# A change to a kernel

A Trainium2 kernel in raw Bass. Each change is traced through the code before it is run; then its result is given, and at the end why.

## The inputs

From the reference program:

~~~python
D_MODEL = 1024
BATCH = 1
SEQ = 1024
DEPTH = 1
DEC_BATCH = 8
DEC_SEQ = 8
PAST_LEN = 2048
PAGE_SIZE = 128
D_ATTN = D_MODEL // 2
D_CONV = D_MODEL - D_ATTN
HEAD_DIM = 64
N_HEADS = D_ATTN // HEAD_DIM
N_KV_HEADS = 2
KV_DIM = N_KV_HEADS * HEAD_DIM
WINDOW = 128
BLOCK = 128
CONV_WIDTH = 31
CONV_GROUPS = 8
MEM_LEN = 256
MEM_HEADS = 4
MEM_HEAD_DIM = D_MODEL // MEM_HEADS
N_GROUPS = 4
EXPERTS_PER_GROUP = 8
N_EXPERTS = N_GROUPS * EXPERTS_PER_GROUP
TOP_K = 2
D_EXPERT = D_MODEL // 4
D_IN = D_ATTN + 2 * KV_DIM + 2 * D_CONV
EPS = 1e-6
NEG_INF = -1e30
kernel_name = 'hymba_swa_conformer_hmoe_step'
~~~

The reference program's inputs, by name, type and shape:

~~~text
x_prompt: float32 [1, 1024, 1024]
x_sample: float32 [8, 8, 1024]
cache_swa_k: float32 [1, 8, 128, 2, 64]
cache_swa_v: float32 [1, 8, 128, 2, 64]
state_conv: float32 [1, 8, 30, 512]
cache_mem_k: float32 [1, 8, 256, 4, 256]
cache_mem_v: float32 [1, 8, 256, 4, 256]
mem_prompt: float32 [1, 256, 1024]
norm_mix_g: float32 [1, 1024]
w_in: float32 [1, 1024, 1792]
q_norm_g: float32 [1, 64]
k_norm_g: float32 [1, 64]
attn_sinks: float32 [1, 8]
conv_dw_w: float32 [1, 31, 512]
conv_dw_b: float32 [1, 512]
conv_ln_g: float32 [1, 512]
conv_ln_b: float32 [1, 512]
w_out: float32 [1, 1024, 1024]
norm_xa_g: float32 [1, 1024]
norm_mem_g: float32 [1, 1024]
w_mq: float32 [1, 1024, 1024]
w_mk: float32 [1, 1024, 1024]
w_mv: float32 [1, 1024, 1024]
mq_norm_g: float32 [1, 256]
mk_norm_g: float32 [1, 256]
w_mo: float32 [1, 1024, 1024]
norm_ffn_g: float32 [1, 1024]
w_router_group: float32 [1, 1024, 4]
b_router_group: float32 [1, 4]
w_router_expert: float32 [1, 1024, 32]
b_router_expert: float32 [1, 32]
w_exp_gate: float32 [1, 32, 1024, 256]
w_exp_up: float32 [1, 32, 1024, 256]
w_exp_down: float32 [1, 32, 256, 1024]
~~~

## The kernel

This version passes the check below. Parts that the changes do not touch are left out, as marked.

~~~python
import numpy as np
import concourse.bass as bass
from concourse import mybir
from contextlib import ExitStack
D = 1024
DC = D // 128
SEQ, DEC_B, DEC_T = 1024, 8, 8
NS = DEC_B * DEC_T
NTOK = SEQ + NS
HEADS, HD, KVH = 8, 64, 2
CONV, TAPS = 512, 31
CC = CONV // 128
PAST = TAPS - 1
DIN = 512 + 2 * 128 + 2 * CONV
MEM, MH, MHD = 256, 4, 256
NG, EPG = 4, 8
NE, FE = 32, 256
NT = 9
# ... lines 19 to 36 left out
def shape_constants():
# ... lines 38 to 48 left out
    dn = tq[:, None] - (t % DEC_T)[None, :]
    rows = []
# ... lines 51 to 69 left out
def rows_of(s):
    return NS if s == 0 else 128
def build(nc, i, o):
# ... lines 73 to 78 left out
    with ctx:
# ... lines 80 to 83 left out
        W = sb("W", 38912)
        RIN, ROUT, RMQ, RMO = 0, 14336, 22528, 30720
        G = sb("G", 12800)
        cst = sb("cst", 256)
        ident, meanw = cst[:, 0:128], cst[:, 128:256]
        cvec = sb("cvec", 48)
# ... lines 90 to 96 left out
        WR = sb("WR", DC * 36)
# ... lines 98 to 103 left out
        st = sb("st", 96)
        def view(base, off, *dims):
            n = int(np.prod(dims))
            v = base[:, off:off + n]
            if len(dims) == 2:
                return v.rearrange("p (a b) -> p a b", a=dims[0])
            if len(dims) == 3:
                return v.rearrange("p (a b c) -> p a b c", a=dims[0], b=dims[1])
            if len(dims) == 4:
                return v.rearrange("p (a b c d) -> p a b c d", a=dims[0], b=dims[1], c=dims[2])
            return v
# ... lines 115 to 122 left out
        XR = [view(G, 4096 + 1024 * r, D) for r in range(4)]
        Z = view(G, 8192, D)
        HT = view(G, 9216, DC, 128)
        QN = view(G, 10240, 512)
        QT = view(G, 10752, 4, 128)
        KT = [view(G, 11264 + 128 * r, 128) for r in range(3)]
        VV = [view(G, 11648 + 128 * r, 128) for r in range(3)]
        KN = view(G, 12032, 128)
        TMP = view(G, 12160, 512)
        LND = view(G, 12672, 128)
        S = view(W, RMO, HEADS, 256)
# ... lines 134 to 137 left out
        UT = [view(W, RMO + 5120 + 640 * r, CC, 160) for r in range(2)]
        UTS = view(W, RMO + 5120, CC, DEC_B, PAST + DEC_T)
# ... lines 140 to 142 left out
        JUNK = view(W, RMO, D)
# ... lines 144 to 155 left out
        SS = view(W, RMO, KVH, 2, 256)[:, :, :, 0:192]
# ... lines 157 to 161 left out
        Z3 = view(W, ROUT + 3072, D)
# ... lines 163 to 182 left out
        down8, T_TOP, T_KEY, T_OG, T_SEL, T_O = tt(8), tt(4), tt(EPG), tt(NG), tt(EPG), tt(2, EPG)
# ... lines 184 to 191 left out
        R_T9, R_PG, R_E2, R_EG = rt(NT), rt(NT), rt(NT), rt(NT, NG)
# ... lines 193 to 195 left out
        R_GE, R_PM = rt(PASSES + 1, 2 * NT), rt(PASSES, 2 * NT)
        assert _r[0] <= 4096
# ... lines 198 to 204 stand in the diff
        YB = [view(W, ROUT + 4096 + 1024 * r, D) for r in range(2)]
        EB = [view(W, ROUT + 6144 + 256 * r, FE) for r in range(2)]
        AB = [view(W, ROUT + 6656 + 256 * r, FE) for r in range(2)]
        AT = [view(W, ROUT + 7168 + 256 * r, 2, 128) for r in range(2)]
        XS = [view(G, a, D) for a in (0, 1024, 2048, 3072, 8192)] + [XR[s % 4] for s in range(5, NT)]
        CY = [view(W, a + 1024 * r, D) for a in (12288, 28672, 36864) for r in range(2)]
        B = [ctx.enter_context(nc.psum_tensor(f"bank{k}", [128, 512], f32)) for k in range(8)]
        x1_d = nc.dram_tensor("x1_scratch", [NTOK, D], f32).ap()
        x2_d = nc.dram_tensor("x2_scratch", [NTOK, D], f32).ap()
        z3_d = nc.dram_tensor("z3_scratch", [NTOK, D], f32).ap()
        y_d = [nc.dram_tensor(f"y_scratch{g}", [PER_PASS * 128 + (OVER * 128 if g == PASSES - 1 else 0), D], f32).ap() for g in range(PASSES)]
        xs_flat = i["x_sample"].rearrange("b t d -> (b t) d")
        xp_flat = i["x_prompt"].rearrange("b t d -> (b t) d")
        def tok_rows(t, s):
# ... lines 219 to 226 stand in the diff
            moved_out vec_tdone vec_ready mhalf_ready mean_eps
            x_sq x_rs z_ready zt_done ht_ready
            mk_done mv_done mk_sq mk_ssq mk_rs mk_normed mkn_ready mv_ready mkt_done mktA_ready mktD_ready mem_out
            pq_done pub_done qn_ready kn_ready v_ready kvu_out
            ub_sig u_ready qT_done uT_done kT_done qT_ready uT_ready kT_ready
            skt_done skt_ready qp2_zero qp2_ready sst_done sst_ready
            sc_done s_ready nm_ready s_exp p_ready ptA_done ptD_done ptA_ready ptD_ready pvA_done pvD_done otA_ready ot2D_ready
# ... lines 234 to 239 left out
        AFTER, ALIAS = {}, {}
# ... lines 241 to 301 left out
        x_in, x1_in, x1_out, x2_out = ring("x_in", 4), ring("x1_in", 4), ring("x1_out", 4), ring("x2_out", 4)
# ... lines 303 to 317 left out
        def load_expert(eng, e, u, landed):
            if isinstance(e, int):
                g, up, dn = i["w_exp_gate"][0, e], i["w_exp_up"][0, e], i["w_exp_down"][0, e]
# ... lines 321 to 329 stand in the diff
            return dst, src
        def gather_ot(g):
            src = B[7 - g][:, 0:256].rearrange("p (e h q) -> p e h q", e=2, h=MH)
            return OT2.rearrange("p (h e) t -> p e h t", e=2)[:, :, :, 32 * g:32 * g + 32], src
        def load_rows(eng, dst, src, landed):
            rows = src.rearrange("(c p) n -> p c n", p=128)
            for c in range(0, DC, 2):
                eng.dma_start(dst[:, c:c + 2, :], rows[:, c:c + 2, :]).then_inc(landed, 16)
        block = ctx.enter_context(nc.Block())
        @block.sync
        def _(sp):
            kc = i["consts"]
            sp.dma_start(cst[:, :], kc[:, 0:256]).then_inc(M["c_in"], 16)
            sp.dma_start(STAGE[V_MEM:V_MEM + 8, :], i["norm_mem_g"][0].rearrange("(c p) -> c p", p=128)).then_inc(M["memg_in"], 16)
            mem = i["mem_prompt"][0]
            sp.dma_start(XR[0], mem[0:128, :]).then_inc(x_in[0], 16)
            wk, wv = (i[n][0].rearrange("(c p) n -> p c n", p=128) for n in ("w_mk", "w_mv"))
            for c in range(4):
# ... lines 348 to 354 stand in the diff
            for half in range(2):
# ... lines 356 to 361 stand in the diff
            for c in range(4):
                sp.dma_start(w_mv[:, 2 * c:2 * c + 2, :], wv[:, 2 * c:2 * c + 2, :]).then_inc(wmv_in[c // 2], 16)
            for s in range(2):
# ... lines 365 to 372 stand in the diff
            for g in range(2):
                sp.dma_start(SST[0:4 * PAST, g, :], i["state_conv"][0, 4 * g:4 * g + 4].rearrange("b t c -> (b t) c")).then_inc(M["skv_in"], 16)
# ... lines 375 to 388 left out
            for it in range(NT + 2):
                s1, s3 = it, it - 2
                if s3 >= 0:
                    sp.wait_ge(M["x1_ready"], 2 * s3 + 2)
                    k = (s3 + 2) % 4
                    sp.dma_start(tok_rows(x1_d, s3), XR[k][0:rows_of(s3), :]).then_inc(x1_out[k], 16)
                if 2 <= it + 2 < NT:
# ... lines 396 to 398 left out
                    else:
                        sp.wait_ge(M["z_ready"], it + 1)
                    sp.dma_start(XR[k], x_rows(it + 2)).then_inc(x_in[k], 16)
                if s1 == 0:
                    sp.wait_ge(M["kn_ready"], 1)
                    sp.wait_ge(M["v_ready"], 1)
                    sp.wait_ge(M["u_ready"], 1)
                    for b in range(DEC_B):
                        rows = slice(b * DEC_T, (b + 1) * DEC_T)
                        sp.dma_start(o["swa_k_s"][0, b, 128 - DEC_T:128].rearrange("t h d -> t (h d)"), KN[rows, :]).then_inc(M["kvu_out"], 16)
                        sp.dma_start(o["swa_v_s"][0, b, 128 - DEC_T:128].rearrange("t h d -> t (h d)"), VV[0][rows, :]).then_inc(M["kvu_out"], 16)
                        sp.dma_start(o["conv_s"][0, b, PAST - DEC_T:PAST], U[rows, :]).then_inc(M["kvu_out"], 16)
                if s1 == NT - 1:
                    sp.wait_ge(M["kn_ready"], NT)
                    sp.wait_ge(M["v_ready"], NT)
                    sp.wait_ge(M["u_ready"], NT)
                    sp.dma_start(o["swa_k_p"][0, 0].rearrange("t h d -> t (h d)"), KN).then_inc(M["kvu_out"], 16)
                    sp.dma_start(o["swa_v_p"][0, 0].rearrange("t h d -> t (h d)"), VV[(NT - 1) % 3]).then_inc(M["kvu_out"], 16)
# ... lines 417 to 504 left out
            sp.wait_ge(M["mem_out"], 64)
        @block.gpsimd
        def _(pool):
# ... lines 508 to 510 left out
            def rsqrt(src, dst, rs_sem, mul):
                pool.tensor_scalar(dst, src, mul, EPS, ALU.mult, ALU.add).then_inc(M["mean_eps"], 1)
# ... lines 513 to 516 left out
            def norm_x(n, rows):
                pool.wait_ge(M["x_sq"], n + 1)
                rsqrt(st[0:rows, n % 2:n % 2 + 1], st[0:rows, 2 + n % 2:3 + n % 2], "x_rs", 1.0 / D)
            norm_x(0, 128)
            pool.wait_ge(M["mk_ssq"], 1)
            rsqrt(st[:, 4:8], st[:, 8:12], "mk_rs", 1.0 / MHD)
            norm_x(1, 128)
            pool.wait_ge(M["mk_ssq"], 2)
            rsqrt(st[:, 4:8], st[:, 8:12], "mk_rs", 1.0 / MHD)
            norm_x(2, rows_of(0))
            norm_x(3, rows_of(1))
            for it in range(NT + 2):
# ... lines 529 to 532 left out
                    rsqrt(st[0:n, 90:91], st[0:n, 91:92], "ln_rs", 1.0)
                if s1 < NT:
# ... lines 535 to 541 stand in the diff
            pool.wait_ge(M["wo_done"], 2 * NT)
            pool.memset(PTP, 0.0).then_inc(M["ptp_zero"], 1)
            for it in range(NT + 2):
                s1, s2, s3 = it, it - 1, it - 2
                if s3 >= 0:
                    n = rows_of(s3)
                    pool.wait_ge(M["z3_sq"], AFTER["z3_sq"] + s3 + 1)
                    rsqrt(st[0:n, 40:41], st[0:n, 41:42], "z3_rs", 1.0 / D)
# ... lines 550 to 553 left out
                if s1 + 1 < NT:
                    norm_x(s1 + NT + 3, rows_of(s1 + 1))
            def gather(col, landed, buf):
                pool.indirect_dma_start(out=buf, out_offset=None, in_=z3_d,
                                        in_offset=bass.IndirectOffsetOnAxis(ap=col, axis=0),
                                        bounds_check=NTOK - 1, oob_is_err=False).then_inc(landed, 16)
# ... lines 560 to 599 left out
        def _(pe):
# ... lines 601 to 616 left out
            def ln_variance(s3):
                n3 = rows_of(s3)
# ... lines 619 to 622 left out
            def ln_spread(s3):
                n3 = rows_of(s3)
# ... lines 625 to 667 left out
            for it in range(NT + 2):
                s1, s2, s3 = it, it - 1, it - 2
                if s1 < NT:
                    n1 = rows_of(s1)
# ... lines 672 to 677 left out
                if 0 <= s2 < NT:
# ... lines 679 to 700 left out
                    if s2 == 0:
                        for b in range(DEC_B):
                            rows, at = slice(32 * (b % 4), 32 * (b % 4) + 32), 256 * (b // 4)
# ... lines 704 to 719 left out
                if 0 <= s3:
                    n3 = rows_of(s3)
# ... lines 722 to 761 left out
                if 0 <= s2 < NT:
# ... lines 763 to 770 left out
                    for k, kt in enumerate(kts):
# ... lines 772 to 775 left out
                        for h in range(2 if s2 == 0 else 4):
                            src = SS[:, 0, h, keys] if s2 == 0 else S[:, h, keys]
                            mm = pe.transpose(B[4 * k][0:nk, h * 128:(h + 1) * 128], src, ident)
                        mm.then_inc(M["ptA_done"], 1)
                        for h in range(2 if s2 == 0 else 4):
                            src = SS[:, 1, h, keys] if s2 == 0 else S[:, 4 + h, keys]
# ... lines 782 to 842 left out
            for it in range(NT + 3):
                s1, s2, s3, s4 = it, it - 1, it - 2, it - 3
                if s1 < NT:
                    n1 = rows_of(s1)
# ... lines 847 to 943 left out
                if 0 <= s3 < NT:
                    n3 = rows_of(s3)
                    pe.wait_ge(M["z3_ready"], AFTER["z3_ready"] + s3 + 1)
# ... lines 947 to 963 left out
                if 0 <= s3 < NT:
                    pe.wait_ge(M["h3_ready"], AFTER["h3_ready"] + 2 * s3 + 2)
                    pe.wait_ge(M["wr_in"], 32)
                    wr = view(WR, 0, DC, 36)
# ... lines 968 to 978 left out
            def turn_rows(n, u, rows_in, count, banks=(0, 1)):
                pe.wait_ge(rows_in, count)
                for half in range(2):
                    for c in range(4):
                        k = 4 * half + c
                        mm = pe.transpose(B[half][:, c * 128:(c + 1) * 128], ZG[u][:, k * 128:(k + 1) * 128], ident)
# ... lines 985 to 991 stand in the diff
                    for c in range(2):
                        mm = pe.matmul(B[6 + half][:, :], AT[par][:, c, :], WD[u][:, c, 512 * half:512 * half + 512], start=(c == 0), stop=(c == 1))
# ... lines 994 to 1050 left out
                    pe.wait_ge(M["over_yD"], AFTER["over_yD"] + n)
        @block.scalar
# ... lines 1053 to 1060 stand in the diff
                for half in range(2):
                    act.wait_ge(M["mk_done"], 2 * m + half + 1)
                    if half == 0:
                        act.wait_ge(M["zt_done"], 2 * m + 2)
                    act.activation(Z[:, 512 * half:512 * half + 512], B[2 + half][:, :], ACT.Square).then_inc(M["mk_sq"], 1)
                if m == 0:
                    act.wait_ge(M["vec_tdone"], 2)
                    act.activation(cvec[:, 8:NV], B[6][:, 8:NV], ACT.Copy).then_inc(M["vec_ready"], 1)
                    act.activation(view(dwT, 0, CC, TAPS), B[6][:, 64:192].rearrange("p (c t) -> p c t", c=CC)[:, :, 0:TAPS], ACT.Copy).then_inc(M["vec_ready"], 1)
                act.wait_ge(x_in[m + 1], 16)
                act.wait_ge(M["x_sq"], m + 1)
                sum_sq(m + 1, 128 if m == 0 else rows_of(0), XR[m + 1])
                for half in range(2):
                    act.wait_ge(M["mv_done"], 2 * m + half + 1)
                    act.activation(MV[:, m, 512 * half:512 * half + 512], B[4 + half][:, :], ACT.Copy).then_inc(M["mv_ready"], 1)
                act.wait_ge(M["mkt_done"], 2 * m + 1)
                act.activation(MKT[:, 0:4, m * 128:(m + 1) * 128], B[6][:, :].rearrange("p (c t) -> p c t", c=4), ACT.Copy).then_inc(M["mktA_ready"], 1)
                act.wait_ge(M["mkn_ready"], m + 1)
# ... lines 1079 to 1084 stand in the diff
                s1, s2, s3 = it, it - 1, it - 2
                if 0 <= s2 < NT:
                    n2 = rows_of(s2)
                    act.wait_ge(M["kT_done"], s2 + 1)
                    if s2 >= 2:
                        act.wait_ge(M["sc_done"], 4 * (s2 - 1))
                    act.activation(KT[s2 % 3][:, 0:n2], B[3][:, 256:256 + n2], ACT.Copy).then_inc(M["kT_ready"], 1)
# ... lines 1092 to 1094 left out
                    src = B[6][:, :].rearrange("p (j t) -> p j t", j=4)[:, :, 0:n2]
                    if s2 == 0:
                        act.activation(QTS.rearrange("p b j t -> p j b t"), src.rearrange("p j (b t) -> p j b t", t=DEC_T), ACT.Copy, scale=cvec[:, V_GQ:V_GQ + 1]).then_inc(M["qT_ready"], 1)
                    else:
                        act.activation(QT, src, ACT.Copy, scale=cvec[:, V_GQ:V_GQ + 1]).then_inc(M["qT_ready"], 1)
                    act.wait_ge(M["uT_done"], s2 + 1)
                    src = B[7][:, :].rearrange("p (c t) -> p c t", c=CC)
                    if s2 == 0:
                        act.activation(UTS[:, :, :, PAST:PAST + DEC_T], src[:, :, 0:n2].rearrange("p c (b t) -> p c b t", t=DEC_T), ACT.Copy).then_inc(M["uT_ready"], 1)
                    else:
                        act.wait_ge(M["conv_tap"], CC * TAPS * max(s2 - 1, 1))
                        act.wait_ge(M["halo"], s2)
                        act.activation(UT[s2 % 2][:, :, PAST:PAST + 128], src, ACT.Copy).then_inc(M["uT_ready"], 1)
                    act.wait_ge(M["nm_ready"], s2 + 1)
                    c0, c1 = key_range(s2)
                    for h in range(4 if s2 == 0 else HEADS):
                        sh = SS[:, h // 2, h % 2, :] if s2 == 0 else S[:, h, c0:c1]
                        act.activation(sh, sh, ACT.Exp, bias=st[:, 50 + h:51 + h], scale=SCALE,
                                       accum_out=st[:, 58 + h:59 + h]).then_inc(M["s_exp"], 2 if s2 == 0 else 1)
                    nh = 4 if s2 == 0 else HEADS
                    act.activation(st[:, 74:74 + nh], st[:, 66:66 + nh], ACT.Exp).then_inc(M["s_exp"], 1)
                if 0 <= s3:
                    n3 = rows_of(s3)
                    act.wait_ge(M["xc_ready"], s3 + 1)
                    act.activation(TMP[:, 0:CC * n3], Y[s3].rearrange("p c t -> p (c t)"), ACT.Square).then_inc(M["ln_sq"], 1)
                if 0 <= s2 < NT:
                    act.wait_ge(M["den_ready"], AFTER["den_ready"] + s2 + 1)
                    for h in range(nh):
                        sh = SS[:, h // 2, h % 2, :] if s2 == 0 else S[:, h, c0:c1]
                        a = act.activation(sh, sh, ACT.Copy, scale=st[:, 82 + h:83 + h])
                    a.then_inc(M["p_ready"], 1)
                if 0 <= s3:
                    act.wait_ge(M["ln_scaled"], AFTER["ln_scaled"] + s3 + 1)
                    for c in range(CC):
                        act.activation(Y[s3][:, c, :], Y[s3][:, c, :], ACT.Identity, bias=cvec[:, V_LNB + c:V_LNB + c + 1],
                                       scale=cvec[:, V_LNG + c:V_LNG + c + 1]).then_inc(M["v_act"], 1)
# ... lines 1131 to 1136 stand in the diff
                    if s1 >= 1:
                        act.wait_ge(M["uT_done"], s1)
                    if s1 == 1:
                        act.wait_ge(M["kvu_out"], 16 * 3 * DEC_B)
                    act.activation(U[0:n1, :], B[4][0:n1, :], ACT.Sigmoid).then_inc(M["ub_sig"], 1)
                    if s1 == 0:
                        for half in range(2):
                            act.wait_ge(M["skt_done"], half + 1)
                            act.activation(SKT[:, 4 * half:4 * half + 4, :], B[6 + half][:, :].rearrange("p (b t) -> p b t", b=4), ACT.Copy).then_inc(M["skt_ready"], 1)
# ... lines 1146 to 1153 left out
                if 0 <= s2 < NT:
# ... lines 1155 to 1157 left out
                    for k, kt in enumerate(kts):
                        nk = n2 if s2 == 0 and kt else 128
                        act.wait_ge(M["ptA_done"], seen + k + 1)
                        if k == 0 and s2 >= 1:
                            act.wait_ge(M["pvD_done"], s2)
                        if s2 == 0:
                            act.activation(pt[0:nk, kt, 0, :], B[4 * k][0:nk, 0:256], ACT.Copy).then_inc(M["ptA_ready"], 1)
                        else:
                            act.activation(pt[:, kt, 0:4, :], B[4 * k][:, :].rearrange("p (h t) -> p h t", h=4), ACT.Copy).then_inc(M["ptA_ready"], 1)
                    if len(kts) == 2:
                        act.wait_ge(M["ptD_done"], seen + 2)
                        if s2 == 0:
# ... lines 1170 to 1200 stand in the diff
                    if s2 >= 1:
                        act.wait_ge(M["wo_done"], 2 * s2)
                        act.activation(OT, B[6][:, :].rearrange("p (j t) -> p j t", j=4), ACT.Copy).then_inc(M["otA_ready"], 1)
                    else:
                        act.activation(OT[:, :, 0:NS].rearrange("p j (b t) -> p b j t", t=DEC_T),
                                       B[6][:, 0:4 * NS].rearrange("p (b j t) -> p b j t", b=DEC_B, j=4), ACT.Copy).then_inc(M["otA_ready"], 1)
                if it == NT + 1:
                    act.wait_ge(x1_in[0], 16)
                    act.wait_ge(M["ptD_done"], 2 * NT - 1)
                    sum_sq(NT + 2, rows_of(0), XR[0])
            for it in range(NT + 2):
                s1, s2, s3 = it, it - 1, it - 2
                if 0 <= s3:
                    n3 = rows_of(s3)
                    act.wait_ge(M["x2_ready"], AFTER["x2_ready"] + 2 * s3 + 2)
                    act.activation(SQ2[0:n3, :], XR[s3 % 4][0:n3, :], ACT.Square, accum_out=st[0:n3, 40:41]).then_inc(M["z3_sq"], 1)
                if s2 == 0:
                    for b in range(DEC_B):
                        for mt in range(2):
# ... lines 1220 to 1222 left out
                            act.activation(MKTB[b % 2][:, 0:4, mt * 128:(mt + 1) * 128], B[4 if mt == 0 else 0][:, :].rearrange("p (c t) -> p c t", c=4), ACT.Copy).then_inc(M["mkbA_ready"], 1)
                if 0 <= s2 < NT:
# ... lines 1225 to 1228 left out
                    if s2 == 0:
                        for g in range(2):
                            act.activation(S2S[:, g, :], B[2][:, 256 * g:256 * g + 256], ACT.Exp, bias=st[:, 50 + g:51 + g], scale=MSCALE,
                                           accum_out=st[:, 58 + g:59 + g]).then_inc(M["s2_exp"], 2)
                    for h in range(MH if s2 else 0):
                        act.activation(S2[0:n2, h, :], B[2 + h // 2][0:n2, 256 * (h % 2):256 * (h % 2) + 256], ACT.Exp, bias=st[0:n2, 50 + h:51 + h], scale=MSCALE,
                                       accum_out=st[0:n2, 58 + h:59 + h]).then_inc(M["s2_exp"], 1)
# ... lines 1236 to 1238 left out
                    if s2 == 0:
                        act.wait_ge(M["ptp_zero"], 1)
                        for b in range(4):
                            dst, src = spread_pt(0, b)
# ... lines 1243 to 1245 left out
                        dst, src = gather_ot(0)
                        act.activation(dst, src, ACT.Copy).then_inc(M["ot2A_ready"], 1)
                    else:
                        act.activation(PT2[:, 0, :, 0:n2], B[0][:, :].rearrange("p (h t) -> p h t", h=4)[:, :, 0:n2], ACT.Copy).then_inc(M["pt2A_ready"], 1)
# ... lines 1250 to 1252 left out
                if s1 < NT:
                    n1 = rows_of(s1)
# ... lines 1255 to 1258 left out
                if s1 + 1 < NT:
                    nxt = s1 + 1
# ... lines 1261 to 1264 left out
                    act.activation(SQ2[0:rows_of(nxt), :], XR[nxt % 4][0:rows_of(nxt), :], ACT.Square,
                                   accum_out=st[0:rows_of(nxt), (nxt + NT + 2) % 2:(nxt + NT + 2) % 2 + 1]).then_inc(M["x_sq"], 1)
# ... lines 1267 to 1292 left out
        def _(dve):
# ... lines 1294 to 1300 left out
            def norm_z(n, rows, src):
                dve.wait_ge(M["x_rs"], n + 1)
                if n >= 1:
                    dve.wait_ge(M["zt_done"], 2 * n)
                dve.tensor_scalar(Z[0:rows, :], src[0:rows, :], st[0:rows, 2 + n % 2:3 + n % 2], None, ALU.mult).then_inc(M["z_ready"], 1)
            def take_hT(n, rows, v, banks=(1, 0)):
                for half in range(2):
                    dve.wait_ge(M["zt_done"], 2 * n + half + 1)
                    src = B[banks[half]][:, :].rearrange("p (c t) -> p c t", c=4)[:, :, 0:rows]
                    dve.tensor_tensor(HT[:, 4 * half:4 * half + 4, 0:rows], src, gain(v + 4 * half, 4, rows), ALU.mult).then_inc(M["ht_ready"], 1)
            link(dve.memset(LG[:, :], 0.0))
            dve.wait_ge(x_in[0], 16)
            norm_z(0, 128, XR[0])
            for m in range(2):
# ... lines 1315 to 1328 left out
                if m:
                    dve.wait_ge(M["mkt_done"], 2)
                    dve.wait_ge(M["mem_out"], 32)
# ... lines 1332 to 1339 left out
                dve.tensor_tensor(MK_N, MK_N, bc(GMK, MH, 1), ALU.mult).then_inc(M["mkn_ready"], 1)
                dve.wait_ge(M["mkt_done"], 2 * m + 2)
                dve.tensor_copy(MKT[:, 4:8, m * 128:(m + 1) * 128], B[7][:, :].rearrange("p (c t) -> p c t", c=4)).then_inc(M["mktD_ready"], 1)
            def conv_taps(s, k0, k1):
                n = rows_of(s)
                base = CC * TAPS * s
                for k in range(k0, k1):
                    tap, c = k // CC, k % CC
                    w = dwT[:, c * TAPS + tap:c * TAPS + tap + 1]
                    if s == 0:
                        src = UTS[:, c, :, tap:tap + DEC_T]
                        y = Y[s][:, c, :].rearrange("p (b t) -> p b t", t=DEC_T)
                    else:
                        src = UT[s % 2][:, c, tap:tap + 128]
                        y = Y[s][:, c, :]
                    if tap == 0:
                        dve.tensor_scalar(y, src, w, cvec[:, V_DWB + c:V_DWB + c + 1], ALU.mult, ALU.add).then_inc(M["conv_tap"], 1)
# ... lines 1357 to 1363 stand in the diff
                    n1 = rows_of(s1)
                    if s1 >= 1:
                        dve.wait_ge(M["pua_done"], AFTER["pua_done"] + s1)
# ... lines 1367 to 1374 stand in the diff
                if 1 <= s3:
                    conv_taps(s3, CUTS[5], CC * TAPS)
                if 0 <= s2 < NT:
                    if s2 == 0:
                        dve.wait_ge(M["skv_in"], 80)
                        link(dve.tensor_tensor(JSINK, sink_bc[:, :].rearrange("p (k j) -> p k j", k=KVH), bc(JROW, KVH, 1), ALU.mult))
                        link(dve.tensor_reduce(sink_r[:, 0:KVH], JSINK, X, ALU.add))
                        link(dve.tensor_scalar(sink_r[:, KVH:2 * KVH], sink_r[:, 0:KVH], 1.0 / SCALE, None, ALU.mult))
                        dve.wait_ge(M["mem_out"], 64)
                    if s2 == 1:
                        dve.wait_ge(M["dist_in"], 16)
                    dve.wait_ge(M["x_sq"], min(s2 + 4, NT + 2))
                    if s2 == 0:
                        for kv in range(KVH):
# ... lines 1389 to 1409 left out
                if 0 <= s3:
                    n3 = rows_of(s3)
                    dve.wait_ge(M["ln1_done"], s3 + 1)
                    dve.tensor_tensor(Y[s3], Y[s3], bc(B[7][:, 0:n3], CC, 1), ALU.subtract).then_inc(M["xc_ready"], 1)
# ... lines 1414 to 1424 left out
                if 0 <= s3:
                    dve.wait_ge(M["ln2_done"], s3 + 1)
                    dve.tensor_copy(st[0:n3, 90:91], B[7][0:n3, 128:129]).then_inc(M["lnr_ready"], 1)
                if 0 <= s2 < NT:
                    conv_taps(s2, CUTS[0], CUTS[1])
                if 0 <= s3:
                    dve.wait_ge(M["ln_rs"], s3 + 1)
                    dve.tensor_scalar(LND[0:n3, 0:n3], ident[0:n3, 0:n3], st[0:n3, 91:92], float(CONV), ALU.mult, ALU.mult).then_inc(M["ln_diag"], 1)
                if 0 <= s2 < NT:
                    conv_taps(s2, CUTS[1], CUTS[2])
                if 0 <= s3:
# ... lines 1436 to 1442 stand in the diff
                    if s3 >= 1:
                        dve.wait_ge(M["wo_done"], 2 * s3)
                    dve.wait_ge(M["v_act"], CC * (s3 + 1))
                    dve.tensor_tensor(CT[:, :, 0:n3], Y[s3], tmp.rearrange("p (c t) -> p c t", c=CC), ALU.mult).then_inc(M["ct_ready"], 1)
                if 0 <= s2 < NT:
                    dve.wait_ge(M["ptD_done"], seen + 1)
                    if s2 >= 1:
                        dve.wait_ge(M["pvD_done"], s2)
# ... lines 1451 to 1453 left out
                        dve.tensor_copy(pt[:, kts[0], 4:8, :], B[1][:, :].rearrange("p (h t) -> p h t", h=4)).then_inc(M["ptD_ready"], 1)
                if s1 < NT:
# ... lines 1456 to 1464 stand in the diff
                    if s1:
                        dve.wait_ge(M["qT_done"], s1)
                    for kv in range(2):
                        a = dve.tensor_tensor(qdst[:, kv], B[2][0:n1, 256 * kv:256 * kv + 256].rearrange("p (j d) -> p j d", j=4),
                                              bc(st[0:n1, 22 + 4 * kv:26 + 4 * kv], HD, 2), ALU.mult)
                    a.then_inc(M["qn_ready"], 1)
# ... lines 1471 to 1478 stand in the diff
                        dve.wait_ge(M["wo_done"], 2 * s3 + half + 1)
                        cols = slice(512 * half, 512 * half + 512)
                        dve.tensor_tensor(xr[0:n3, cols], B[half][0:n3, :], xr[0:n3, cols], ALU.add).then_inc(M["x1_ready"], 1)
                if 0 <= s2 < NT:
                    if s2 + 1 < NT:
                        dve.wait_ge(M["conv_tap"], CC * TAPS * max(s2, 1))
# ... lines 1485 to 1543 left out
            for it in range(NT + 3):
                s1, s2, s3, s4 = it, it - 1, it - 2, it - 3
                if s1 < NT:
                    n1 = rows_of(s1)
# ... lines 1548 to 1570 left out
                if 0 <= s3 < NT:
                    n3 = rows_of(s3)
                    dve.wait_ge(M["z3_rs"], AFTER["z3_rs"] + s3 + 1)
# ... lines 1574 to 1580 stand in the diff
                        link(dve.tensor_reduce(st[:, 42:44], B[2][:, :].rearrange("p (g m) -> p g m", g=2), X, ALU.max))
                        dve.tensor_scalar(st[:, 50:52], st[:, 42:44], -MSCALE, None, ALU.mult).then_inc(M["nm2_ready"], 1)
# ... lines 1583 to 1587 left out
                        for b in range(4):
                            dst, src = spread_pt(1, b)
                            a = dve.tensor_copy(dst, src)
# ... lines 1591 to 1594 left out
                        dst, src = gather_ot(1)
                        dve.tensor_copy(dst, src).then_inc(M["ot2D_ready"], 1)
# ... lines 1597 to 1618 left out
                if 0 <= s3 < NT:
                    for half in range(2):
# ... lines 1621 to 1623 left out
                        src = B[half][:, :].rearrange("p (c t) -> p c t", c=4)[:, :, 0:n3]
                        dve.tensor_tensor(H3[:, 4 * half:4 * half + 4, 0:n3], src, gain(V_FFN + 4 * half, 4, n3), ALU.mult).then_inc(M["h3_ready"], 1)
# ... lines 1626 to 1710 left out
            def route_rest(n):
# ... lines 1712 to 1715 left out
                elif n == 2:
                    route_over(0, NT)
                elif n == 3:
                    route_over(NT, 2 * NT)
                elif n == 4:
                    route_eids()
                elif n == OVER_AT:
# ... lines 1723 to 1727 left out
            def take_rows(banks, buf, done, count, ready):
                for half in range(2):
# ... lines 1730 to 1736 stand in the diff
                at = 2 * NT * g + k * NT + s
                dve.wait_ge(cy_in[q % CRING], 16 * (q // CRING + 1))
# ... lines 1739 to 1800 left out
~~~

## The check

Each version is built for the chip and then run in the instruction-level simulator with its race detector on. The run must end, and the outputs must be finite and agree with the reference within bounds. A version can fail by a data race, a semaphore race, a deadlock, NaN or inf, wrong values, a read of memory that it has not written, or a refusal by the build. The simulator fills memory that was never written with NaN and refuses most reads of bytes that still belong to an earlier tile.

## Change 1, to the kernel above

~~~diff
--- before.py
+++ after.py
@@ -198,7 +198,7 @@
         RRO, RQO = view(G, 9216, 2 * NT, 128), view(G, 11520, 2 * NT, OVER)
         gm = dwT[:, 0:PASSES * 2 * NT]
         SLOT = [0, 6144, RMQ, RMO]
-        WGU = [view(W, a, DC, 2 * FE) for a in SLOT]
+        WGU = [view(W, a, 2, DC, FE) for a in SLOT]
         WD = [view(W, a + 4096, 2, D) for a in SLOT]
         ZG = [view(W, ROUT + 1024 * r, D) for r in range(2)]
         HG = [view(W, ROUT + 2048 + 1024 * r, DC, 128) for r in range(2)]
@@ -219,8 +219,8 @@
             return t[SEQ:NTOK, :] if s == 0 else t[(s - 1) * 128:s * 128, :]
         def x_rows(s):
             return xs_flat if s == 0 else xp_flat[(s - 1) * 128:s * 128, :]
-        V_MEM, V_MIX, V_XA, V_FFN, V_DWB, V_LNG, V_LNB, V_GQ, V_MQ = 0, 8, 16, 24, 32, 36, 40, 44, 45
-        NV = 47
+        V_MEM, V_MIX, V_XA, V_DWB, V_LNG, V_LNB, V_GQ, V_MQ, V_FFN = 0, 8, 16, 24, 28, 32, 36, 37, 39
+        NV = 39
         def ring(name, n):
             return [sem(f"{name}{r}") for r in range(n)]
         M = {n: sem(n) for n in """c_in memg_in small_in bc_in win_in wout_in wmq_in wmo_in dist_in wr_in skv_in rconst_in
@@ -321,9 +321,11 @@
             else:
                 g, up, dn = (i[n][0, bass.ds(e, 1)].rearrange("o a b -> (o a) b")
                              for n in ("w_exp_gate", "w_exp_up", "w_exp_down"))
-            eng.dma_start(WGU[u][:, :, 0:FE], g.rearrange("(c p) n -> p c n", p=128)).then_inc(landed, 16)
-            eng.dma_start(WGU[u][:, :, FE:2 * FE], up.rearrange("(c p) n -> p c n", p=128)).then_inc(landed, 16)
-            eng.dma_start(WD[u], dn.rearrange("(c p) n -> p c n", p=128)).then_inc(landed, 16)
+            eng.dma_start(WGU[u][:, 0], g.rearrange("(p c) n -> p c n", c=DC)).then_inc(landed, 16)
+            eng.dma_start(WGU[u][:, 1], up.rearrange("(p c) n -> p c n", c=DC)).then_inc(landed, 16)
+            eng.dma_start(WD[u], dn.rearrange("(p c) n -> p c n", c=2)).then_inc(landed, 16)
+        def by_row(rows, c):
+            return rows.rearrange("p (c f) -> p f c", c=c)
         def spread_pt(mt, b):
             dst = PTP[:, 2 * mt:2 * mt + 2, b, :].rearrange("p g (h q) -> p g h q", h=MH)[:, :, :, DEC_T * b:DEC_T * b + DEC_T]
             src = B[mt][:, 0:256].rearrange("p (g h q) -> p g h q", g=2, h=MH)[:, :, :, DEC_T * b:DEC_T * b + DEC_T]
@@ -348,7 +350,7 @@
                 sp.dma_start(w_mk[:, 2 * c:2 * c + 2, :], wk[:, 2 * c:2 * c + 2, :]).then_inc(wmk_in[c], 16)
             sp.dma_start(XR[1], mem[128:256, :]).then_inc(x_in[1], 16)
             r = V_MIX
-            for name, n in (("norm_mix_g", 8), ("norm_xa_g", 8), ("norm_ffn_g", 8),
+            for name, n in (("norm_mix_g", 8), ("norm_xa_g", 8),
                             ("conv_dw_b", 4), ("conv_ln_g", 4), ("conv_ln_b", 4)):
                 sp.dma_start(STAGE[r:r + n, :], i[name][0].rearrange("(c p) -> c p", p=128)).then_inc(M["small_in"], 16)
                 r += n
@@ -356,6 +358,7 @@
                 sp.dma_start(STAGE[V_GQ:V_GQ + 1, 64 * half:64 * half + 64], i["q_norm_g"]).then_inc(M["small_in"], 16)
             sp.dma_start(STAGE[V_MQ:V_MQ + 2, :], i["mq_norm_g"][0].rearrange("(c p) -> c p", p=128)).then_inc(M["small_in"], 16)
             sp.dma_start(DWS[0:TAPS, :], i["conv_dw_w"][0]).then_inc(M["small_in"], 16)
+            sp.dma_start(cvec[:, V_FFN:V_FFN + DC], i["norm_ffn_g"][0].rearrange("(p c) -> p c", c=DC)).then_inc(M["small_in"], 16)
             for dst, name, n in ((GMK, "mk_norm_g", MHD), (gk_bc[:, :], "k_norm_g", HD), (sink_bc[:, :], "attn_sinks", HEADS),
                                  (br_bc[:, 0:NG], "b_router_group", NG), (br_bc[:, NG:36], "b_router_expert", NE)):
                 sp.dma_start(dst, i[name].to_broadcast([128, n])).then_inc(M["bc_in"], 16)
@@ -365,8 +368,8 @@
                 sp.dma_start(XR[s + 2][0:rows_of(s), :], x_rows(s)).then_inc(x_in[s + 2], 16)
             load_rows(sp, w_in, i["w_in"][0], M["win_in"])
             wr = view(WR, 0, DC, 36)
-            sp.dma_start(wr[:, :, 0:NG], i["w_router_group"][0].rearrange("(c p) n -> p c n", p=128)).then_inc(M["wr_in"], 16)
-            sp.dma_start(wr[:, :, NG:36], i["w_router_expert"][0].rearrange("(c p) n -> p c n", p=128)).then_inc(M["wr_in"], 16)
+            sp.dma_start(wr[:, :, 0:NG], i["w_router_group"][0].rearrange("(p c) n -> p c n", c=DC)).then_inc(M["wr_in"], 16)
+            sp.dma_start(wr[:, :, NG:36], i["w_router_expert"][0].rearrange("(p c) n -> p c n", c=DC)).then_inc(M["wr_in"], 16)
             sp.wait_ge(M["mk_done"], 4)
             sp.dma_start(SK, i["cache_swa_k"][0].rearrange("b s h d -> s b (h d)")).then_inc(M["skv_in"], 16)
             sp.dma_start(SV, i["cache_swa_v"][0].rearrange("b s h d -> s b (h d)")).then_inc(M["skv_in"], 16)
@@ -535,7 +538,9 @@
                     n = rows_of(s1)
                     pool.wait_ge(M["qk_ssq"], AFTER["qk_ssq"] + 2 * s1 + 2)
                     rsqrt(st[0:n, 12:22], st[0:n, 22:32], "qk_rs", 1.0 / HD)
-                if 0 < s1 and s1 + 1 < NT:
+                if s1 == 0:
+                    norm_x(4, rows_of(2))
+                elif s1 >= 2 and s1 + 1 < NT:
                     norm_x(s1 + 3, rows_of(s1 + 1))
             norm_x(NT + 2, rows_of(0))
             pool.memset(QP2, 0.0).then_inc(M["qp2_zero"], 1)
@@ -985,7 +990,7 @@
                     yield mm
             def gate_up(u, par):
                 for c in range(DC):
-                    mm = pe.matmul(B[2 + par][:, :], HG[par][:, c, :], WGU[u][:, c, :], start=(c == 0), stop=(c == DC - 1))
+                    mm = pe.matmul(B[2 + par][:, :], HG[par][:, c, :], WGU[u][:, :, c, :], start=(c == 0), stop=(c == DC - 1))
                 return mm
             def down(u, par):
                 for half in range(2):
@@ -1053,8 +1058,8 @@
         def _(act):
             act.wait_ge(M["vec_tdone"], 1)
             act.activation(cvec[:, 0:8], B[6][:, 0:8], ACT.Copy).then_inc(M["vec_ready"], 1)
-            def sum_sq(n, rows, src):
-                act.activation(JUNK[0:rows, :], src[0:rows, :], ACT.Square, accum_out=st[0:rows, n % 2:n % 2 + 1]).then_inc(M["x_sq"], 1)
+            def sum_sq(n, rows, src, junk=JUNK):
+                act.activation(junk[0:rows, :], src[0:rows, :], ACT.Square, accum_out=st[0:rows, n % 2:n % 2 + 1]).then_inc(M["x_sq"], 1)
             act.wait_ge(x_in[0], 16)
             sum_sq(0, 128, XR[0])
             for m in range(2):
@@ -1079,6 +1084,24 @@
                 act.dma_start(o["mem_k"][0, 0, m * 128:(m + 1) * 128].rearrange("t h d -> t (h d)"), MK_N.rearrange("p h d -> p (h d)")).then_inc(M["mem_out"], 16)
                 act.wait_ge(M["mv_ready"], 2 * m + 2)
                 act.dma_start(o["mem_v"][0, 0, m * 128:(m + 1) * 128].rearrange("t h d -> t (h d)"), MV[:, m, :]).then_inc(M["mem_out"], 16)
+            def squares(s1):
+                n1 = rows_of(s1)
+                if s1:
+                    act.wait_ge(M["qk_rs"], AFTER["qk_rs"] + s1)
+                act.wait_ge(M["pkv_done"], AFTER["pkv_done"] + s1 + 1)
+                if s1 >= 1:
+                    act.wait_ge(M["kT_done"], s1)
+                for h in range(KVH):
+                    a = act.activation(KN[0:n1, HD * h:HD * h + HD], B[3][0:n1, HD * h:HD * h + HD], ACT.Square, accum_out=st[0:n1, 20 + h:21 + h])
+                a.then_inc(M["qk_ssq"], 1)
+                if s1 >= 3:
+                    act.wait_ge(M["pvA_done"], s1 - 1)
+                    act.wait_ge(M["pvD_done"], s1 - 1)
+                act.activation(VV[s1 % 3][0:n1, :], B[3][0:n1, 128:256], ACT.Copy).then_inc(M["v_ready"], 1)
+                act.wait_ge(M["pq_done"], s1 + 1)
+                for h in range(HEADS):
+                    a = act.activation(QN[0:n1, HD * h:HD * h + HD], B[2][0:n1, HD * h:HD * h + HD], ACT.Square, accum_out=st[0:n1, 12 + h:13 + h])
+                a.then_inc(M["qk_ssq"], 1)
             act.wait_ge(x_in[3], 16)
             sum_sq(3, rows_of(1), XR[3])
             for it in range(NT + 2):
@@ -1131,6 +1154,8 @@
                     act.wait_ge(M["v_act"], CC * (s3 + 1))
                     act.wait_ge(M["ln2_done"], s3 + 1)
                     act.activation(TMP[:, 0:CC * n3], Y[s3].rearrange("p c t -> p (c t)"), ACT.Sigmoid).then_inc(M["ln_sig"], 1)
+                if s1 == 0:
+                    squares(0)
                 if s1 < NT:
                     n1 = rows_of(s1)
                     act.wait_ge(M["pub_done"], s1 + 1)
@@ -1170,31 +1195,20 @@
                             act.activation(pt[0:n2, 1, 1, :], B[6][0:n2, 0:256], ACT.Copy).then_inc(M["ptA_ready"], 1)
                         else:
                             act.activation(pt[:, 1, 4:8, :], B[6][:, :].rearrange("p (h t) -> p h t", h=4), ACT.Copy).then_inc(M["ptA_ready"], 1)
-                if s1 < NT:
-                    if s1:
-                        act.wait_ge(M["qk_rs"], AFTER["qk_rs"] + s1)
-                    act.wait_ge(M["pkv_done"], AFTER["pkv_done"] + s1 + 1)
-                    if s1 >= 1:
-                        act.wait_ge(M["kT_done"], s1)
-                    for h in range(KVH):
-                        a = act.activation(KN[0:n1, HD * h:HD * h + HD], B[3][0:n1, HD * h:HD * h + HD], ACT.Square, accum_out=st[0:n1, 20 + h:21 + h])
-                    a.then_inc(M["qk_ssq"], 1)
-                    if s1 >= 3:
-                        act.wait_ge(M["pvA_done"], s1 - 1)
-                        act.wait_ge(M["pvD_done"], s1 - 1)
-                    act.activation(VV[s1 % 3][0:n1, :], B[3][0:n1, 128:256], ACT.Copy).then_inc(M["v_ready"], 1)
-                    act.wait_ge(M["pq_done"], s1 + 1)
-                    for h in range(HEADS):
-                        a = act.activation(QN[0:n1, HD * h:HD * h + HD], B[2][0:n1, HD * h:HD * h + HD], ACT.Square, accum_out=st[0:n1, 12 + h:13 + h])
-                    a.then_inc(M["qk_ssq"], 1)
+                if 1 <= s1 < NT:
+                    squares(s1)
                 if s1 < NT:
                     nxt = s1 + 1
-                    if s2 >= 0:
+                    if s2 >= 1:
                         act.wait_ge(M["ptD_done"], seen + len(kts))
-                    if 0 < s1 and nxt < NT:
+                    if s1 == 0:
+                        act.wait_ge(M["z_ready"], 3)
+                        act.wait_ge(M["mem_out"], 64)
+                        act.wait_ge(x_in[0], 32)
+                        sum_sq(4, rows_of(2), XR[0], view(W, RMO + 1024, D))
+                    elif s1 >= 2 and nxt < NT:
                         act.wait_ge(x_in[(nxt + 2) % 4], 16 * ((nxt + 2) // 4 + 1))
-                        src = XR[(nxt + 2) % 4]
-                        sum_sq(nxt + 2, rows_of(nxt), src)
+                        sum_sq(nxt + 2, rows_of(nxt), XR[(nxt + 2) % 4])
                 if 0 <= s2 < NT:
                     act.wait_ge(M["pvA_done"], s2 + 1)
                     act.wait_ge(M["pvD_done"], s2 + 1)
@@ -1357,7 +1371,7 @@
                     else:
                         dve.wait_ge(M["conv_tap"], base + k - CC + 1)
                         dve.scalar_tensor_tensor(y, src, w, y, ALU.mult, ALU.add).then_inc(M["conv_tap"], 1)
-            CUTS = [28, 40, 60, 68, 80, 116]
+            CUTS = [28, 40, 60, 68, 92, 116]
             for it in range(NT + 2):
                 s1, s2, s3 = it, it - 1, it - 2
                 if s1 < NT:
@@ -1367,8 +1381,8 @@
                     else:
                         dve.wait_ge(M["mv_done"], 4)
                     take_hT(s1 + 2, n1, V_MIX, (5, 4) if s1 else (1, 0))
-                    if s1 == 0:
-                        norm_z(3, rows_of(1), XR[3])
+                    if s1 <= 1:
+                        norm_z(s1 + 3, rows_of(s1 + 1), XR[(s1 + 3) % 4])
                 if 0 <= s2 < NT:
                     n2 = rows_of(s2)
                     c0, c1 = key_range(s2)
@@ -1436,7 +1450,7 @@
                     dve.wait_ge(M["ln3_done"], s3 + 1)
                     dve.tensor_tensor(Y[s3], Y[s3], bc(B[7][:, 256:256 + n3], CC, 1), ALU.mult).then_inc(M["ln_scaled"], 1)
                 if 0 <= s2 < NT:
-                    conv_taps(s2, CUTS[2], CUTS[3])
+                    conv_taps(s2, CUTS[2], CUTS[3] if s2 else CC * TAPS)
                 if 0 <= s3:
                     tmp = TMP[:, 0:CC * n3]
                     dve.wait_ge(M["ln_sig"], s3 + 1)
@@ -1456,9 +1470,9 @@
                     dve.wait_ge(M["ub_sig"], s1 + 1)
                     dve.wait_ge(M["pua_done"], AFTER["pua_done"] + s1 + 1)
                     dve.tensor_tensor(U[0:n1, :], B[5][0:n1, :], U[0:n1, :], ALU.mult).then_inc(M["u_ready"], 1)
-                    if 0 <= s2 < NT:
+                    if 1 <= s2 < NT:
                         conv_taps(s2, CUTS[3], CUTS[4])
-                    if 1 <= s1 and s1 + 1 < NT:
+                    if 2 <= s1 and s1 + 1 < NT:
                         norm_z(s1 + 3, rows_of(s1 + 1), XR[(s1 + 3) % 4])
                     dve.wait_ge(M["qk_rs"], AFTER["qk_rs"] + s1 + 1)
                     qdst = QN[0:n1, :].rearrange("p (j k d) -> p k j d", j=4, k=2)
@@ -1471,8 +1485,8 @@
                     kdst = KN[0:n1, :].rearrange("p (h d) -> p h d", h=KVH)
                     link(dve.tensor_tensor(kdst, B[3][0:n1, 0:128].rearrange("p (h d) -> p h d", h=KVH), bc(st[0:n1, 30:32], HD, 2), ALU.mult))
                     dve.tensor_tensor(kdst, kdst, bc(gk_bc[0:n1, :], KVH, 1), ALU.mult).then_inc(M["kn_ready"], 1)
-                if 0 <= s2 < NT:
-                    conv_taps(s2, CUTS[4 if s1 < NT else 3], CUTS[5] if s2 else CC * TAPS)
+                if 1 <= s2 < NT:
+                    conv_taps(s2, CUTS[4 if s1 < NT else 3], CUTS[5])
                 if 0 <= s3:
                     xr = XR[(s3 + 2) % 4]
                     for half in range(2):
@@ -1574,7 +1588,7 @@
                     if s3:
                         dve.wait_ge(M["z3_out"], 16 * s3)
                         dve.wait_ge(M["z3t_done"], AFTER["z3t_done"] + 2 * s3)
-                    dve.tensor_scalar(Z3[0:n3, :], XR[s3 % 4][0:n3, :], st[0:n3, 41:42], None, ALU.mult).then_inc(M["z3_ready"], 1)
+                    dve.tensor_scalar(by_row(Z3[0:n3, :], DC), XR[s3 % 4][0:n3, :].rearrange("p (f c) -> p f c", c=DC), st[0:n3, 41:42], None, ALU.mult).then_inc(M["z3_ready"], 1)
                 if 0 <= s2 < NT:
                     if s2 == 0:
                         dve.wait_ge(M["mkb_used"], DEC_B)
@@ -1730,7 +1744,7 @@
                     dve.wait_ge(done, count + half)
                     dve.tensor_tensor(buf[:, 4 * half:4 * half + 4, :], B[half][:, :].rearrange("p (c t) -> p c t", c=4), gain(V_FFN + 4 * half, 4), ALU.mult).then_inc(ready, 1)
             def activate(p, e, a):
-                return dve.tensor_tensor(a, B[2 + p][:, FE:2 * FE], e, ALU.mult)
+                return dve.tensor_tensor(by_row(a, 2), B[2 + p][:, FE:2 * FE].rearrange("p (f c) -> p f c", c=2), e.rearrange("p (f c) -> p f c", c=2), ALU.mult)
             def combine(q):
                 g, s, k = q // (2 * NT), q % (2 * NT) // 2, q % 2
                 n = rows_of(s)
~~~

### Trace

1. The diff, hunk by hunk.
   - `WGU` changes from `(DC, 2*FE)` to `(2, DC, FE)`.
   - V_* indices are renumbered; `NV` goes 47 to 39; `V_FFN` = 39.
   - Expert DMAs read `(p c)` rows; helper `by_row` is added.
   - norm_ffn_g leaves the STAGE loop and goes by DMA straight to `cvec`, on `small_in`.
   - Router DMAs read `(p c)`.
   - Pool: `norm_x(4)` moves to s1=0.
   - PE: `gate_up` takes `WGU[u][:, :, c, :]`.
   - ACT: `sum_sq` gains a junk argument; `squares` is factored out and moved earlier at s1=0; sum_sq(4) moves to it=0 with junk at RMO+1024; a `ptD_done` wait goes away at s2=0.
   - DVE: `CUTS[4]` goes 80 to 92; `norm_z(4)` moves earlier; s2=0 convolution taps are regrouped.
   - DVE: Z3 and the expert activation are written permuted.

2. Vector columns. The loop starts at `r = V_MIX` = 8: mix 8..15, xa 16..23, dw_b 24..27, ln_g 28..31, ln_b 32..35. These match V_XA 16, V_DWB 24, V_LNG 28, V_LNB 32. GQ is row 36, MQ rows 37 and 38, so NV=39. FFN takes columns 39..46 of the 48 in `cvec`. ACT writes `cvec[:, 8:NV]` = 8..38, disjoint from the DMA.

3. Does the `small_in` total move? Before: 6 names + 2 halves + mq + dw = 10 DMAs, 160. After: 5 + 2 + 1 + 1 + 1 = 10, again 160. The PE wait is left out, but a wait for the full count still has the same total and now also covers the FFN columns. These are first needed at H3, far later. The PE transpose of STAGE is also left out; the printed copy range follows NV.

4. Feature permutation. `by_row(Z3, 8)` is "p (c f) -> p f c", so Z3 column c*128+f receives XR column f*8+c. Example: Z3 column 129 (c=1, f=1) receives feature 9. A transpose of chunk c puts feature 8p+c on partition p. Router weights under `(p c)` hold row 8p+c at [p, c]. The gain `cvec[p, 39+c]` holds norm_ffn_g[8p+c]. The three agree. Rows gathered from `z3_d` should carry the same order (its store is left out); `turn_rows` takes chunks k*128, and `take_rows` applies `V_FFN + 4*half`. Gate and up weights are also row 8p+c. The contraction is over the same set of features. The residual uses XR, which stays unpermuted.

5. Gate/up operand. `WGU[u][:, :, c, :]` is [128, 2, 256] with step 2048 between halves, inside one partition. It streams gate 0..255, then up 256..511, into a 512-column fp32 bank, the Trainium skill's limit for one matmul (PSUM page). The up half is still `B[2 + p][:, FE:2*FE]`. Is a three-dimensional moving operand with a two-dimensional output a risk? Element counts are equal (512), the partition step is dim 0 alone, and no printed line forbids it. WGU's size is still 4096 columns, so `WD` at a+4096 does not overlap.

6. Hidden permutation. `activate` writes a[c*128+f] = up[2f+c]*e[2f+c], f in 0..127. A transpose of chunk c places unit 2p+c on partition p, and `WD` under "(p c) n", c=2, holds row 2p+c. They agree. Shapes are all [128,128,2]. The tensor inputs are one PSUM and one SBUF operand, which DVE allows.

7. Pool counts. Old calls were norm_x(4..10) at s1=1..7. New calls are norm_x(4) at s1=0 and norm_x(5..10) at s1=2..7, then 11. No index is missing or repeated. ACT gives sum_sq 4 at s1=0 and nxt+2 = 5..10 at s1=2..7. DVE gives norm_z(3), norm_z(4) early and 5..10 late. The three lists match.

8. Can the new it=0 chain deadlock? ACT sum_sq(4) waits `z_ready` 3, which norm_z(2) gives; the loop's first DVE normalization is norm_z(3), so norm_z(2) is taken as the pre-loop one (its line is left out). It also waits `mem_out` 64, from four DMAs that ACT already issued (4 x 16), and `x_in[0]` 32, from SP's it=0 load `XR[k], x_rows(2)`, issued before SP waits on `kn_ready`. Pool reaches norm_x(4) after `qk_ssq` 2, given by squares(0), ahead of sum_sq(4) on ACT. DVE's norm_z(4) at it=1 waits `x_rs` 5. None of these needs DVE it=1. squares(0) needs `pkv_done` and `pq_done`; PE's it=0 body is left out, and no printed line makes those projections wait on the U sigmoid or `skt_ready`, the work now placed after them.

9. Statistics columns. sum_sq(4) writes st[0], last read by Pool norm_x(2). `z_ready` 3 comes after norm_z(2), which waits `x_rs` 3, so that read is over. norm_x(4) then writes st[2], which norm_z(2) read before `z_ready` 3. norm_z(4) reads st[2] after `x_rs` 5. sum_sq(5) writes st[1] at it=2; norm_x(3) precedes norm_x(4) on Pool, and ACT's it=2 `qk_rs` wait is for a later Pool step still. Closed.

10. The new junk at RMO+1024..2047. SS at s2=0 lies within 2*2*256 = 1024 columns, RMO..RMO+1023, so DVE's wait for `x_sq` 4 there need not cover sum_sq(4). With the ordinary JUNK it would overlap; the argument avoids that. S at s2=1 covers 2048 columns and DVE first waits `x_sq` min(5, 11) = 5, which covers sum_sq(4). At s2=2 it waits 6, covering sum_sq(5). Earlier holders: the memory-K output is guarded by `mem_out` 64, and ACT has already waited for both `skt_done` halves. Whether another s=0 buffer (SKT, SV) lies in that kilocolumn is in left-out view lines, so nothing rests on it.

11. The dropped `ptD_done` wait at it=1. It protected JUNK from reads of SS by the PE. No sum_sq runs at it=1 now, and ACT's next printed waits are `pvA_done` and `pvD_done` 1. At it=2, `s2 >= 1` keeps the wait before sum_sq(5) touches S. Closed.

12. Moved squares(0). Writes go to KN, VV[0], QN and st[12:22]. By then ACT has passed `mkn_ready` 2, `vec_tdone` 2 and `mv_done` 4, so setup readers ahead of those are finished. For s1≥1 the call sits where the block was. PSUM reads of B[3] and B[2] follow their done waits, and DVE's reads come after `qk_rs`.

13. norm_z(4) early on DVE. Z was last read by the transposes of n=3; take_hT(3) has just waited `zt_done` 8, and norm_z(4) waits 8 itself. XR[0] holds x_rows(2) through `x_in[0]` 32 → `x_sq` 5 → `x_rs` 5. XR[0] is not reloaded before its residual use, since x1 for s3=2 goes to XR[(2+2)%4].

14. Convolution taps, total 4*31 = 124. s2=0: up to 28, 40, 60, then 60..124; both later calls are skipped by `1 <= s2`, and the tail by `1 <= s3`. s2=4: 60..68, 68..92, 92..116, then 116..124 next trip. s2=8 (s1=9): 60..68, 68..116, tail at s3=8. Each tap once, in order. The wait `CC*TAPS*max(s2,1)` at s2=0 is 124, already issued. ACT's wait for 124 at s2=1 is met as well.

15. Weighing. Permutations, counts, statistics columns and tap ranges all close. The riskiest new access is ACT's junk write at RMO+1024. Toward S it is closed by `dve.wait_ge(M["x_sq"], min(s2 + 4, NT + 2))`, toward memory output by `mem_out` 64. The residue is left-out buffer placement and PE order. The forecast is a pass.

Verdict before the run: it passes the check (chance of passing: 84 in 100).

### Result

The version passed the check. It also gave the right result on a Trainium2 chip.

## Why change 1 passed

A near version failed with a data race:

~~~text
RaceCondition: Single-core race (core 0)
WRITE(W) without proper synchronization with prior op READ(W) that updates mem_out to 48, but this WRITE only waited on mem_out >= 32. The prior op is SDMA packets on HWDGE queue of Activation (qActDynamicHW) engines 0,1,2,3,4,5,6,7,8,9,10,11,12,13,14,15 (#2 on engine 0).
Prior Instruction I-5206 : ACT DMACopy wait:S[mkn_ready]>=2 out=[dt.float32@out_mem_k_set+131072:[[1024, 128], [1, 1024]]] in=[dt.float32@W_set+31744:[[38912, 128], [1, 1024]]] queue=qActDynamicHW mode=Copy oob_is_err=True cce_op=AluOpType.bypass single_packet=False ant_dge_precooked=True  update:S[mem_out]+=16
[cut]
~~~

From that version to this one:

~~~diff
--- before.py
+++ after.py
@@ -1204,4 +1204,5 @@
                     if s1 == 0:
                         act.wait_ge(M["z_ready"], 3)
+                        act.wait_ge(M["mem_out"], 64)
                         act.wait_ge(x_in[0], 32)
                         sum_sq(4, rows_of(2), XR[0], view(W, RMO + 1024, D))
~~~

The easiest place to break is `sum_sq(4, rows_of(2), XR[0], view(W, RMO + 1024, D))`. With `RMO` = 30720, its throwaway squares start at column 31744 of `W`. The near version's message names a DMA issued by ACT, I-5206, which reads 1024 columns from `W_set+31744` into `o["mem_k"]` and raises `mem_out` to 48. That is the m = 1 copy of `MK_N`: the same 1024 columns. The message cuts off the writer, so the `sum_sq(4)` activation is only likely. It fits because the sole differing line is `act.wait_ge(M["mem_out"], 64)`, and the write had waited for only 32.

ACT issued that DMA itself, but issuing it does not finish it. The Trainium skill's DMA page says only the full semaphore increment shows the transfer is complete. Four transfers of 16 make 64, so the wait covers I-5206 and the last `mem_v` copy.

On the other side, `SS` ends before `RMO+1024`. At s2 = 1 `S` does reach those columns, and `dve.wait_ge(M["x_sq"], min(s2 + 4, NT + 2))` asks for 5, which `sum_sq(4)` supplies. The old code needed no such wait on ACT there, because no `sum_sq` ran at s1 = 0.

The trace in hindsight. The forecast was right. Step 10 decided it, with step 8's count of `mem_out` 64: it named the junk write, the memory-K output beneath it and the wait. Step 8 rested on PE's left-out it=0 body and on a left-out line for norm_z(2). Step 10 left open whether `SKT` or `SV` shares the columns, and step 4 left the `z3_d` store unseen. The pass shows no deadlock, no race and no wrong order of features from these in the simulator. The chip run gave the right result. The near message also fixes the address of the `MK_N` read, which the left-out view lines hid: 31744 = 30720 + 1024.

To carry over. When a throwaway write is moved earlier onto a buffer that an outgoing DMA reads, check that the writer is ordered after that DMA's completion, for instance by a wait for the full count of its semaphore, even if the same engine issued the DMA. Then check that the buffer's next user waits for the throwaway write.
